# A change to a kernel

A Trainium2 kernel in Tile for eight cores. Each change is traced through the code before it is run; then its result is given, and at the end why.

## The inputs

From the reference program:

~~~python
D_MODEL = 1024
BATCH = 1
SEQ = 1024
DEPTH = 1
SSM_D_INNER = D_MODEL
SSM_HEAD_DIM = 64
SSM_HEADS = SSM_D_INNER // SSM_HEAD_DIM
SSM_GROUPS = 4
SSM_STATE = 128
SSM_CONV = 4
SSM_CHUNK = 128
SSM_CONV_DIM = SSM_D_INNER + 2 * SSM_GROUPS * SSM_STATE
ATT_D = D_MODEL
ATT_HEAD_DIM = 64
ATT_HEADS = ATT_D // ATT_HEAD_DIM
ATT_BLOCK = 128
RMS_EPS = 1e-6
IN_SPLITS = (SSM_D_INNER, SSM_CONV_DIM, SSM_HEADS, ATT_D, ATT_D, ATT_D, ATT_HEADS, ATT_D, D_MODEL, D_MODEL)
IN_COLS = SSM_D_INNER + SSM_CONV_DIM + SSM_HEADS + 4 * ATT_D + ATT_HEADS + 2 * D_MODEL
kernel_name = 'hybrid_ssd_fox_gated_merge'
_drawn_inputs = setup_float32
def setup_float32(seed: int = 0) -> dict:
    key = jax.random.key(0)
    ks = jax.random.split(key, 16)
    f32 = jnp.float32
    nl = DEPTH
    nrm = jax.random.normal
    x = nrm(ks[0], (BATCH, SEQ, D_MODEL), f32)
    pre_norm_g = 1.0 + 0.05 * nrm(ks[1], (nl, D_MODEL), f32)
    w_in = nrm(ks[2], (nl, D_MODEL, IN_COLS), f32) * D_MODEL ** -0.5
    conv_w = nrm(ks[3], (nl, SSM_CONV, SSM_CONV_DIM), f32) * SSM_CONV ** -0.5
    conv_b = 0.02 * nrm(ks[4], (nl, SSM_CONV_DIM), f32)
    dt0 = jnp.exp(jax.random.uniform(ks[5], (nl, SSM_HEADS), f32, minval=math.log(1e-3), maxval=math.log(1e-1)))
    dt_bias = dt0 + jnp.log(-jnp.expm1(-dt0))
    a_log = jnp.log(jax.random.uniform(ks[6], (nl, SSM_HEADS), f32, minval=1.0, maxval=16.0))
    d_skip = 1.0 + 0.1 * nrm(ks[7], (nl, SSM_HEADS), f32)
    ssm_norm_g = 1.0 + 0.05 * nrm(ks[8], (nl, SSM_D_INNER), f32)
    fgate_b = jax.random.uniform(ks[9], (nl, ATT_HEADS), f32, minval=1.0, maxval=4.0)
    w_branch_ssm = nrm(ks[10], (nl, SSM_D_INNER, D_MODEL), f32) * SSM_D_INNER ** -0.5
    w_branch_att = nrm(ks[11], (nl, ATT_D, D_MODEL), f32) * ATT_D ** -0.5
    w_out = nrm(ks[12], (nl, D_MODEL, D_MODEL), f32) * D_MODEL ** -0.5
    post_norm_g = 1.0 + 0.05 * nrm(ks[13], (nl, D_MODEL), f32)
    return {'x': x, 'pre_norm_g': pre_norm_g, 'w_in': w_in, 'conv_w': conv_w, 'conv_b': conv_b,
            'dt_bias': dt_bias, 'a_log': a_log, 'd_skip': d_skip, 'ssm_norm_g': ssm_norm_g,
            'fgate_b': fgate_b, 'w_branch_ssm': w_branch_ssm, 'w_branch_att': w_branch_att,
            'w_out': w_out, 'post_norm_g': post_norm_g}
def setup_float32(seed=0):
    import zlib
    import numpy as np
    out = dict(_drawn_inputs(seed))
    spreads = {}
    factors = {'conv_b': 2.977}
    for name, (base, spread) in spreads.items():
        noise = np.random.default_rng([zlib.crc32(name.encode()), seed]).standard_normal(out[name].shape)
        drawn = base * np.exp(spread * noise) if base else spread * noise
        out[name] = __import__('jax').numpy.asarray(drawn.astype(out[name].dtype))
    for name, factor in factors.items():
        out[name] = (out[name] * factor).astype(out[name].dtype)
    return out
def setup_inputs():
    return {k: jnp.asarray(v).astype(jnp.bfloat16) for k, v in setup_float32(0).items()}
~~~

## The kernel

This version passes the check below.

~~~python
import concourse.bass as bass
import concourse.tile as tile
from concourse import mybir
from concourse.libnrt import PhysicalAddress
from concourse.replica_groups import get_dma_mask_from_physical, logical_to_physical_core_id
F32 = mybir.dt.float32
BF = mybir.dt.bfloat16
ACT = mybir.ActivationFunctionType
ALU = mybir.AluOpType
AX = mybir.AxisListType
T = 1024
KT = 8
EPS = 1e-6
O_Z, O_XS, O_B, O_C, O_DT = 0, 1024, 2048, 2560, 3072
O_Q, O_K, O_V, O_F, O_ZA, O_GS, O_GA = 3088, 4112, 5136, 6160, 6176, 7200, 8224
def input_shard_spec():
    c8 = ("core_a", "core_b", "hbm")
    return {
        "dt_bias": (None, c8),
        "a_log": (None, c8),
        "d_skip": (None, c8),
        "fgate_b": (None, c8),
    }
class Ordered:
    def __init__(self, tc, engine):
        self._tc, self._engine = tc, engine
    def __getattr__(self, name):
        call = getattr(self._engine, name)
        def issue(*args, **kwargs):
            return self._tc.keep_in_program_order(call(*args, **kwargs))
        return issue
def kernel(tc: tile.TileContext, ins: dict, outs: list) -> None:
    nc = tc.nc
    pe, dve, act, pool, sp = (Ordered(tc, e) for e in (nc.tensor, nc.vector, nc.scalar, nc.gpsimd, nc.sync))
    win, out, x2 = ins["w_in"][0], outs[0], ins["x"][0]
    pid = nc.partition_id()
    grp = pid // 2
    groups = [list(range(8))]
    with (
        tc.sbuf_pool(name="sb", bufs=1) as sb,
        tc.psum_pool(name="ps", bufs=1) as ps,
    ):
        _n = [0]
        def S(shape, dt=BF, tag=None, bufs=1):
            _n[0] += 1
            return sb.tile(shape, dt, name=f"t{_n[0]}", tag=tag or f"t{_n[0]}", bufs=bufs)
        def P(tag, shape, dt):
            _n[0] += 1
            return ps.tile(list(shape), dt, name=f"p{_n[0]}", tag=tag, bufs=2)
        def P1(shape=(128, 512), dt=F32):
            return P("b1", shape, dt)
        def PM(shape=(128, 512), dt=F32):
            return P("mm", shape, dt)
        def P2(shape=(128, 1024), dt=F32):
            return P("b2", shape, dt)
        def load_cols(off, n, idx, width=None, tag=None):
            t = S([128, KT, width or n], tag=tag)
            sp.dma_start(out=t[:, :, 0:n], in_=win[:, bass.ds(idx * n + off, n)].rearrange("(k p) c -> p k c", p=128))
            return t
        xb = [S([128, 1024], BF, tag=f"pk{b}", bufs=2) for b in range(8)]
        rows_g = S([8, 128])
        rows = S([23, 128])
        act.dma_start(out=rows_g[:], in_=ins["pre_norm_g"][0].rearrange("(k p) -> k p", p=128))
        for b in range(8):
            sp.dma_start(out=xb[b][:], in_=x2[b * 128:(b + 1) * 128, :])
        wv = S([128, KT, 132])
        hp = S([128, 6])
        for i, off in enumerate((O_DT, O_F)):
            sp.dma_start(out=wv[:, :, 128 + 2 * i:130 + 2 * i], in_=win[:, bass.ds(pid * 2 + off, 2)].rearrange("(k p) c -> p k c", p=128))
        sp.dma_start(out=wv[:, :, 0:128], in_=win[:, bass.ds(pid * 128 + O_V, 128)].rearrange("(k p) c -> p k c", p=128))
        w_q = load_cols(O_Q, 128, pid, tag="w_q")
        for i, nm_ in enumerate(("dt_bias", "fgate_b", "a_log")):
            sp.dma_start(out=hp[:, 2 * i:2 * i + 2], in_=ins[nm_][0:1, :].to_broadcast([128, 2]))
        sp.dma_start(out=rows[0:8, :], in_=ins["ssm_norm_g"][0].rearrange("(k p) -> k p", p=128))
        for i, (off, idx) in enumerate([(0, pid), (1024, grp), (1536, grp)]):
            sp.dma_start(out=rows[8 + 4 * i:12 + 4 * i, :], in_=ins["conv_w"][0][:, bass.ds(idx * 128 + off, 128)])
            sp.dma_start(out=rows[20 + i:21 + i, :], in_=ins["conv_b"][0:1, bass.ds(idx * 128 + off, 128)])
        w_k = load_cols(O_K, 128, pid, tag="w_k")
        dsk16 = S([128, 1])
        for h in range(2):
            sp.dma_start(out=dsk16[h * 64:(h + 1) * 64, :], in_=ins["d_skip"][0:1, h:h + 1].to_broadcast([64, 1]))
        w_xs = load_cols(O_XS, 128, pid, tag="w_xs")
        w_B = load_cols(O_B, 128, grp, tag="w_B")
        w_C = load_cols(O_C, 128, grp, tag="w_C")
        w_z = load_cols(O_Z, 128, pid, tag="w_z")
        w_za = load_cols(O_ZA, 128, pid, tag="w_za")
        w_g = S([128, KT, 2048])
        for k in range(0, KT, 2):
            sp.dma_start(out=w_g[:, k:k + 2, :], in_=win[k * 128:(k + 2) * 128, O_GS:O_GS + 2048].rearrange("(k p) c -> p k c", p=128))
        w_bs = S([128, KT, 1024], tag="w_bs")
        w_ba = S([128, KT, 1024])
        for t, nm_ in ((w_bs, "w_branch_ssm"), (w_ba, "w_branch_att")):
            for k in range(0, KT, 4):
                sp.dma_start(out=t[:, k:k + 4, :], in_=ins[nm_][0][k * 128:(k + 4) * 128, :].rearrange("(k p) c -> p k c", p=128))
        x_own = [S([128, 512]) for _ in range(2)]
        pg_b = S([128, 512])
        for j in range(2):
            js = slice(j * 64, (j + 1) * 64)
            for c in range(2):
                sp.dma_start(out=x_own[c][js, :], in_=x2[bass.ds(pid * 64 + c * 512, 64), j * 512:(j + 1) * 512])
            sp.dma_start(out=pg_b[js, :], in_=ins["post_norm_g"][0:1, j * 512:(j + 1) * 512].to_broadcast([64, 512]))
        ident = S([128, 128])
        tri = S([128, 128])
        mask_qk = S([128, 128])
        mask_kq = S([128, 256])
        for t in (ident, tri, mask_qk, mask_kq):
            dve.memset(t[:], 0.0)
        pool.affine_select(out=ident[:], in_=ident[:], compare_op=ALU.not_equal, fill=1.0, base=0, pattern=[[-1, 128]], channel_multiplier=1)
        warm_w = S([128, 512])
        dve.memset(warm_w[:], 0.0)
        nhalf = S([128, 8], F32)
        dve.memset(nhalf[:], -0.5)
        warm = S([128, 1], F32)
        dve.memset(warm[:], 0.0)
        act.activation(warm[:], warm[:], ACT.Exp)
        onesf = S([128, 128], F32)
        dve.memset(onesf[:], 1.0)
        ones = S([128, 128])
        dve.memset(ones[:], 1.0)
        vx = S([128, 8, 2, 65])
        dve.memset(vx[:, :, :, 64], 1.0)
        lfp = S([128, 8, 2], F32)
        dve.memset(lfp[:, 0, :], 0.0)
        nfs = S([128, 2, 8, 4])
        dve.memset(nfs[:, :, :, 3], 1.0)
        nm = [S([128, 8, 4]) for _ in range(2)]
        for h in range(2):
            dve.memset(nm[h][:, :, 0:3], 1.0)
        raws = [S([128, 3 + T], tag=f"raw{i}") for i in range(3)]
        for r_ in raws:
            dve.memset(r_[:, 0:3], 0.0)
        QA = [S([128, T]) for _ in range(2)]
        KA = [S([128, T]) for _ in range(2)]
        ys_r = S([128, 8, 128])
        ya_r = [S([128, 8, 64]) for _ in range(2)]
        pw = PM()
        for _ in range(12):
            pe.matmul(pw[:], lhsT=warm_w[:, 0:128], rhs=warm_w[:], start=True, stop=True)
        hT = S([128, KT, T], tag="hT")
        ssx = S([128, 8], F32)
        rsx = S([128, 8], F32)
        junk_a = S([128, 1024], tag="junk")
        junk_v = S([128, 1024], tag="yt")
        smalls = S([128, 32], F32)
        def sq_a(b):
            act.activation(junk_a[:], xb[b][:], ACT.Square, accum_out=ssx[:, b:b + 1])
        def sq_v(b):
            dve.scalar_tensor_tensor(out=junk_v[:], in0=xb[b][:], scalar=1.0, in1=xb[b][:], op0=ALU.mult, op1=ALU.mult, accum_out=ssx[:, b:b + 1])
        def rstd(b):
            sl = slice(b, b + 2)
            dve.tensor_scalar(out=rsx[:, sl], in0=ssx[:, sl], scalar1=1024.0 * EPS, scalar2=None, op0=ALU.add)
            pool.tensor_tensor(out=rsx[:, sl], in0=rsx[:, sl], in1=nhalf[:, 0:2], op=ALU.pow)
        def scale(b):
            dve.tensor_scalar(out=xb[b][:], in0=xb[b][:], scalar1=rsx[:, b:b + 1], scalar2=32.0, op0=ALU.mult, op1=ALU.mult)
        def transposes(half, k, on_act):
            pt = (P1 if k % 2 else P2)((128, 512), BF)
            for j in range(4):
                pe.transpose(pt[:, j * 128:(j + 1) * 128], xb[half * 4 + j][:, k * 128:(k + 1) * 128], ident[:])
            dst = hT[:, k, half * 512:(half + 1) * 512]
            if on_act:
                act.activation(dst, pt[:], ACT.Copy, scale=smalls[:, k:k + 1])
            else:
                dve.tensor_scalar(out=dst, in0=pt[:], scalar1=smalls[:, k:k + 1], scalar2=None, op0=ALU.mult)
        u = S([128, 8, 4], F32)
        def vproj(b):
            pv = (PM if b % 2 else P1)()
            for k in range(KT):
                pe.matmul(pv[:, 0:132], lhsT=hT[:, k, b * 128:(b + 1) * 128], rhs=wv[:, k, :], start=(k == 0), stop=(k == KT - 1))
            act.copy(vx[:, b, :, 0:64], pv[:, 0:128].rearrange("p (h d) -> p h d", h=2))
            act.copy(u[:, b, :], pv[:, 128:132])
        def proj(w, half):
            p = PM()
            for k in range(KT):
                pe.matmul(p[:], lhsT=w[:, k, :], rhs=hT[:, k, half * 512:(half + 1) * 512], start=(k == 0), stop=(k == KT - 1))
            return p
        def qproj(half):
            sl = slice(half * 512, (half + 1) * 512)
            p = proj(w_q, half)
            act.activation(QA[0][0:64, sl], p[0:64, :], ACT.Copy, scale=0.125)
            dve.tensor_scalar(out=QA[1][0:64, sl], in0=p[64:128, :], scalar1=0.125, scalar2=None, op0=ALU.mult)
        def kproj(half):
            sl = slice(half * 512, (half + 1) * 512)
            p = proj(w_k, half)
            act.copy(KA[0][0:64, sl], p[0:64, :])
            dve.tensor_copy(KA[1][0:64, sl], p[64:128, :])
        sq_a(0)
        sq_v(1)
        rstd(0)
        sq_a(2)
        sq_v(3)
        rstd(2)
        psm = P1()
        pe.matmul(psm[:, 0:8], lhsT=rows_g[:], rhs=ident[0:8, 0:8], start=True, stop=True)
        act.copy(smalls[:, 0:8], psm[:, 0:8])
        sq_a(4)
        sq_a(5)
        for b in range(4):
            scale(b)
        rstd(4)
        for k in range(8):
            transposes(0, k, k % 2 == 0)
        sq_a(6)
        sq_v(7)
        rstd(6)
        scale(4)
        scale(5)
        for b in range(4):
            vproj(b)
        scale(6)
        scale(7)
        pool.affine_select(out=tri[:], in_=tri[:], compare_op=ALU.is_gt, fill=1.0, base=0, pattern=[[-1, 128]], channel_multiplier=1)
        for h in range(2):
            pool.memset(QA[h][64:67, :], 1.0)
        pool.affine_select(out=mask_qk[:], in_=mask_qk[:], compare_op=ALU.is_ge, fill=-1e30, base=0, pattern=[[-1, 128]], channel_multiplier=1)
        pool.affine_select(out=mask_kq[:], in_=mask_kq[:], compare_op=ALU.is_ge, fill=-1e30, base=-128, pattern=[[1, 256]], channel_multiplier=-1)
        trif = S([128, 128], F32)
        pool.tensor_copy(trif[:], tri[:])
        qproj(0)
        for k in range(8):
            transposes(1, k, k % 2 == 0)
        psm = PM()
        pe.matmul(psm[:, 0:23], lhsT=rows[:], rhs=ident[0:23, 0:23], start=True, stop=True)
        for b in range(4, 8):
            vproj(b)
        dve.tensor_copy(smalls[:, 8:31], psm[:, 0:23])
        dg = S([128, 12, 128])
        for i in range(12):
            pool.tensor_scalar(out=dg[:, i, :], in0=ident[:], scalar1=smalls[:, 16 + i:17 + i], scalar2=None, op0=ALU.mult)
        dsk = S([128, 1], F32)
        pool.tensor_copy(dsk[:], dsk16[:])
        dve.tensor_tensor(out=u[:], in0=u[:], in1=hp[:, 0:4].unsqueeze(1).to_broadcast([128, 8, 4]), op=ALU.add)
        ua = S([128, 32], F32)
        uf = u[:].rearrange("p b c -> p (b c)")
        act.activation(ua[:], uf, ACT.Abs)
        act.activation(ua[:], ua[:], ACT.Exp, scale=-1.0)
        aexp = S([128, 2], F32)
        act.activation(aexp[:], hp[:, 4:6], ACT.Exp)
        act.activation(ua[:], ua[:], ACT.Ln, bias=1.0)
        qproj(1)
        ua3 = ua[:].rearrange("p (b c) -> p b c", c=4)
        dt = S([128, 8, 2], F32)
        lf = S([128, 8, 2], F32)
        da = S([128, 8, 2], F32)
        dve.scalar_tensor_tensor(out=dt[:], in0=u[:, :, 0:2], scalar=0.0, in1=ua3[:, :, 0:2], op0=ALU.max, op1=ALU.add)
        dve.scalar_tensor_tensor(out=lf[:], in0=u[:, :, 2:4], scalar=0.0, in1=ua3[:, :, 2:4], op0=ALU.min, op1=ALU.subtract)
        for h in range(2):
            dve.tensor_scalar(out=da[:, :, h], in0=dt[:, :, h], scalar1=aexp[:, h:h + 1], scalar2=-1.0, op0=ALU.mult, op1=ALU.mult)
        def split(src, n, parts):
            res, cur = [], src
            for i in range(parts):
                hi = S([128, n])
                dve.tensor_copy(hi[:], cur)
                res.append(hi)
                if i + 1 < parts:
                    nxt = S([128, n], F32)
                    dve.tensor_tensor(out=nxt[:], in0=cur, in1=hi[:], op=ALU.subtract)
                    cur = nxt[:]
            return res
        daf = da[:].rearrange("p b h -> p (b h)")
        dtf = dt[:].rearrange("p b h -> p (b h)")
        d2 = split(daf, 16, 2)
        for b in range(1, 8):
            dve.tensor_tensor(out=lfp[:, b, :], in0=lfp[:, b - 1, :], in1=lf[:, b - 1, :], op=ALU.add)
        kproj(0)
        pcs = P1()
        for i in range(2):
            pe.matmul(pcs[:, 0:16], lhsT=tri[:], rhs=d2[i][:], start=(i == 0), stop=(i == 1))
        pf = P1()
        pe.matmul(pf[:, 0:16], lhsT=trif[:], rhs=lf[:].rearrange("p b h -> p (b h)"), start=True, stop=False)
        pe.matmul(pf[:, 0:16], lhsT=onesf[:], rhs=lfp[:].rearrange("p b h -> p (b h)"), start=False, stop=True)
        cs = S([128, 16], F32)
        dve.tensor_copy(cs[:], pcs[:, 0:16])
        nf = S([128, 16], F32)
        dve.tensor_scalar(out=nf[:], in0=pf[:, 0:16], scalar1=-1.0, scalar2=None, op0=ALU.mult)
        n3 = split(nf[:], 16, 3)
        for i in range(3):
            dve.tensor_copy(nfs[:, :, :, i], n3[i][:].rearrange("p (b h) -> p h b", h=2))
        kproj(1)
        seg = S([128, 2, T], F32, tag="seg")
        ecs = S([128, 2, T])
        te = S([128, 16], F32)
        dec = S([128, 16], F32)
        def decays(h, half):
            pb = P1()
            for c4 in range(4):
                c = half * 4 + c4
                for i in range(2):
                    pe.matmul(pb[:, c4 * 128:(c4 + 1) * 128], lhsT=d2[i][:, c * 2 + h:c * 2 + h + 1].to_broadcast([128, 128]), rhs=tri[:], start=(i == 0), stop=(i == 1))
            act.activation(ecs[:, h, half * 512:(half + 1) * 512], pb[:], ACT.Exp)
            for c4 in range(4):
                c = half * 4 + c4
                j = c * 2 + h
                dve.tensor_scalar(out=seg[:, h, c * 128:(c + 1) * 128], in0=pb[:, c4 * 128:(c4 + 1) * 128], scalar1=cs[:, j:j + 1], scalar2=0.0, op0=ALU.subtract, op1=ALU.min)
            ends = pb[:].rearrange("p (c l) -> p c l", l=128)[:, :, 127]
            cs_v = cs[:].rearrange("p (c h) -> p h c", h=2)[:, h, half * 4:(half + 1) * 4]
            dve.tensor_tensor(out=te[:].rearrange("p (c h) -> p h c", h=2)[:, h, half * 4:(half + 1) * 4], in0=ends, in1=cs_v, op=ALU.subtract)
            dve.tensor_copy(dec[:].rearrange("p (c h) -> p h c", h=2)[:, h, half * 4:(half + 1) * 4], ends)
        def frow(h):
            pr = P2()
            for b in range(8):
                pe.matmul(pr[64:68, b * 128:(b + 1) * 128], lhsT=nfs[:, h, b, :], rhs=ident[:], start=True, stop=True)
            act.copy(KA[h][64:68, :], pr[64:68, :])
        def raw(i, w, half):
            p = proj(w, half)
            act.copy(raws[i][:, 3 + half * 512:3 + (half + 1) * 512], p[:])
        conv = [S([128, T]) for _ in range(3)]
        xsT, BT, CT = conv
        def convs(i):
            for half in range(2):
                pc = P1()
                for j in range(4):
                    pe.matmul(pc[:], lhsT=dg[:, i * 4 + j, :], rhs=raws[i][:, j + half * 512:j + half * 512 + 512], start=(j == 0), stop=(j == 3))
                act.activation(conv[i][:, half * 512:(half + 1) * 512], pc[:], ACT.Silu, bias=smalls[:, 28 + i:29 + i])
        szT = S([128, T])
        szaT = S([128, T])
        def gateproj(w, o, half):
            p = proj(w, half)
            act.activation(o[:, half * 512:(half + 1) * 512], p[:], ACT.Silu)
        def maxpass(h, qb):
            p = P2()
            w = (qb + 1) * 128
            for c0 in range(0, w, 512):
                c1 = min(w, c0 + 512)
                last = c1 == w
                pe.matmul(p[:, c0:c1], lhsT=QA[h][0:67, qb * 128:(qb + 1) * 128], rhs=KA[h][0:67, c0:c1], start=True, stop=not last)
                if last:
                    pe.matmul(p[:, qb * 128:w], lhsT=ident[:], rhs=mask_qk[:], start=False, stop=True)
            dve.tensor_reduce(out=nm[h][:, qb, 3:4], in_=p[:, 0:w], op=ALU.max, axis=AX.X, negate=True)
        def maxrow(h):
            pm = P2()
            for b in range(8):
                pe.matmul(pm[64:68, b * 128:(b + 1) * 128], lhsT=nm[h][:, b, :], rhs=ident[:], start=True, stop=True)
            act.copy(QA[h][64:68, :], pm[64:68, :])
        steps = [(h, qb) for h in range(2) for qb in range(8)]
        def maxsteps(n):
            for _ in range(n):
                maxpass(*steps.pop(0))
        decays(0, 0)
        frow(0)
        raw(0, w_xs, 0)
        decays(0, 1)
        frow(1)
        raw(0, w_xs, 1)
        decays(1, 0)
        maxsteps(1)
        raw(1, w_B, 0)
        decays(1, 1)
        decay = S([128, 2, T], tag="dcy")
        maxsteps(1)
        raw(1, w_B, 1)
        act.activation(te[:], te[:], ACT.Exp)
        act.activation(dec[:], dec[:], ACT.Exp)
        for h in range(2):
            act.activation(decay[:, h, :], seg[:, h, :], ACT.Exp)
        w2 = S([128, 16], F32)
        dve.tensor_tensor(out=w2[:], in0=te[:], in1=dtf, op=ALU.mult)
        maxsteps(2)
        convs(0)
        maxsteps(1)
        raw(2, w_C, 0)
        maxsteps(1)
        ptx = P1((128, 1024), BF)
        for c in range(8):
            pe.transpose(ptx[:, c * 128:(c + 1) * 128], xsT[:, c * 128:(c + 1) * 128], ident[:])
        xdt = S([128, 16, 64], tag="w_xs")
        xde = S([128, 16, 64], tag="w_B")
        px3 = ptx[:].rearrange("p (c f) -> p c f", f=64)
        dve.tensor_tensor(out=xde[:], in0=px3, in1=w2[:].unsqueeze(2).to_broadcast([128, 16, 64]), op=ALU.mult)
        dve.tensor_tensor(out=xdt[:], in0=px3, in1=dtf.unsqueeze(2).to_broadcast([128, 16, 64]), op=ALU.mult)
        raw(2, w_C, 1)
        maxsteps(1)
        convs(1)
        maxsteps(1)
        convs(2)
        ptb = P1((128, 1024), BF)
        for c in range(8):
            pe.transpose(ptb[:, c * 128:(c + 1) * 128], BT[:, c * 128:(c + 1) * 128], ident[:])
        Bt = S([128, 1024], tag="w_C")
        act.copy(Bt[:], ptb[:])
        gateproj(w_z, szT, 0)
        G, CE = decay, ecs
        cbm = S([128, T], tag="w_q")
        for half in range(2):
            pcb = P1()
            for c4 in range(4):
                c = half * 4 + c4
                pe.matmul(pcb[:, c4 * 128:(c4 + 1) * 128], lhsT=BT[:, c * 128:(c + 1) * 128], rhs=CT[:, c * 128:(c + 1) * 128], start=True, stop=True)
            dve.tensor_tensor(out=cbm[:, half * 512:(half + 1) * 512].rearrange("p (c l) -> p c l", l=128), in0=pcb[:].rearrange("p (c l) -> p c l", l=128), in1=tri[:].unsqueeze(1).to_broadcast([128, 4, 128]), op=ALU.mult)
        for h in range(2):
            pool.tensor_tensor(out=CE[:, h, :], in0=CT[:], in1=ecs[:, h, :], op=ALU.mult)
        psts = [P1(), P1()]
        for c in range(8):
            pe.matmul(psts[c // 4][:, (c % 4) * 128:(c % 4 + 1) * 128], lhsT=Bt[:, c * 128:(c + 1) * 128], rhs=xde[:, 2 * c:2 * c + 2, :].rearrange("p a b -> p (a b)"), start=True, stop=True)
        prevf = S([128, 8, 128], F32, tag="seg")
        prevb = S([128, 8, 128], tag="w_k")
        dve.tensor_copy(prevf[:, 1, :], psts[0][:, 0:128])
        for c in range(2, 8):
            for h in range(2):
                hs = slice(h * 64, (h + 1) * 64)
                j = (c - 1) * 2 + h
                dve.scalar_tensor_tensor(out=prevf[:, c, hs], in0=prevf[:, c - 1, hs], scalar=dec[:, j:j + 1], in1=psts[(c - 1) // 4][:, (c - 1) % 4 * 128 + h * 64:(c - 1) % 4 * 128 + (h + 1) * 64], op0=ALU.mult, op1=ALU.add)
        maxrow(0)
        gateproj(w_z, szT, 1)
        for h in range(2):
            dve.tensor_tensor(out=G[:, h, :], in0=cbm[:], in1=decay[:, h, :], op=ALU.mult)
        maxsteps(2)
        gateproj(w_za, szaT, 0)
        maxsteps(2)
        gateproj(w_za, szaT, 1)
        act.copy(prevb[:, 1:8, :], prevf[:, 1:8, :])
        maxsteps(4)
        maxrow(1)
        with tc.collective(replica_groups=groups, shared_outs=[ys_r[:], ya_r[0][:], ya_r[1][:]], sems=3) as cc:
            hown = S([128, KT, 128], tag="raw0")
            for c in range(2):
                dve.tensor_copy(hown[:, :, c * 64:(c + 1) * 64], hT[:, :, bass.ds(pid * 64 + c * 512, 64)])
            tg = S([128, 16, 128], tag="tgate")
            def gate(q):
                p = PM()
                for j in range(4):
                    m = q * 4 + j
                    for k in range(KT):
                        pe.matmul(p[:, j * 128:(j + 1) * 128], lhsT=w_g[:, k, m * 128:(m + 1) * 128], rhs=hown[:, k, :], start=(k == 0), stop=(k == KT - 1))
                act.activation(tg[:, q * 4:(q + 1) * 4, :], p[:].rearrange("p (a b) -> p a b", b=128), ACT.Tanh, scale=0.5)
            oa = S([128, 8, 128])
            yaT = [S([128, 512], tag=f"ya{c}") for c in range(2)]
            Pk = {}
            pos = {}
            def scores(c, h, pr):
                p = P2()
                e0 = max(0, pr * 256 - c * 512)
                for i in range(2):
                    kb = 2 * pr + i
                    pe.matmul(p[:, i * 512 + e0:(i + 1) * 512], lhsT=KA[h][0:68, kb * 128:(kb + 1) * 128], rhs=QA[h][0:68, c * 512 + e0:(c + 1) * 512], start=True, stop=(kb < 4 * c))
                    if kb >= 4 * c:
                        d = i * 512 + e0
                        pe.matmul(p[:, d:d + 128 * (i + 1)], lhsT=ident[:], rhs=mask_kq[:, 128 * (1 - i):], start=False, stop=True)
                tag = pr + 2 * h if c == 0 else (pr + 4 * (1 - h))
                e = S([128, 1024], BF, tag=f"pk{tag}", bufs=2)
                act.activation(e[:].rearrange("p (i q) -> p i q", i=2)[:, :, e0:], p[:].rearrange("p (i q) -> p i q", i=2)[:, :, e0:], ACT.Exp)
                Pk[c, h, pr] = e
            def pv(c, h, qbs):
                if (c, h) not in pos:
                    pos[c, h] = P1((128, 4, 65))
                po = pos[c, h]
                for qb in qbs:
                    for kb in range(qb + 1):
                        o = (kb % 2) * 512 + (qb - 4 * c) * 128
                        pe.matmul(po[:, qb % 4, :], lhsT=Pk[c, h, kb // 2][:, o:o + 128], rhs=vx[:, kb, h, :], start=(kb == 0), stop=(kb == qb))
                if qbs[-1] % 4 < 3:
                    return
                rec = S([128, 4], F32, tag="rec", bufs=2)
                dve.reciprocal(rec[:], po[:, :, 64])
                dve.tensor_tensor(out=oa[:, 4 * c:4 * c + 4, h * 64:(h + 1) * 64], in0=po[:, :, 0:64], in1=rec[:].unsqueeze(2).to_broadcast([128, 4, 64]), op=ALU.mult)
            def send_att(c):
                pt = P1((128, 512), BF)
                for j in range(4):
                    pe.transpose(pt[:, j * 128:(j + 1) * 128], oa[:, 4 * c + j, :], ident[:])
                dve.tensor_tensor(out=yaT[c][:], in0=pt[:], in1=szaT[:, c * 512:(c + 1) * 512], op=ALU.mult)
                cc.remote_dma_broadcast_einops(ya_r[c][:], yaT[c][:], remote_sem=cc.sems[1 + c], rearrange="R p (S t) -> S p R t")
                cc.wait_inc(cc.sems[1 + c], 16, acquire=[ya_r[c][:]])
            yT = S([128, 8, 2, 64], tag="w_z")
            def ssd_out(half):
                py = P1()
                for h in range(2):
                    hs = slice(h * 64, (h + 1) * 64)
                    for c4 in range(4):
                        c = half * 4 + c4
                        o = py[hs, c4 * 128:(c4 + 1) * 128]
                        pe.matmul(o, lhsT=xdt[:, 2 * c + h, :], rhs=G[:, h, c * 128:(c + 1) * 128], start=True, stop=(c == 0))
                        if c > 0:
                            pe.matmul(o, lhsT=prevb[:, c, hs], rhs=CE[:, h, c * 128:(c + 1) * 128], start=False, stop=True)
                sl = slice(half * 512, (half + 1) * 512)
                yt = S([128, 512], tag="yt")
                dve.scalar_tensor_tensor(out=yt[:], in0=xsT[:, sl], scalar=dsk[:, 0:1], in1=py[:], op0=ALU.mult, op1=ALU.add)
                dve.tensor_tensor(out=yT[:, :, half, :], in0=yt[:].rearrange("p (s t) -> p s t", t=64), in1=szT[:, sl].rearrange("p (s t) -> p s t", t=64), op=ALU.mult)
            scores(0, 0, 0)
            scores(0, 0, 1)
            ssd_out(0)
            ssd_out(1)
            cc.remote_dma_broadcast_einops(ys_r[:], yT[:].rearrange("p s c t -> p (s c t)"), remote_sem=cc.sems[0], rearrange="R p (S t) -> S p R t")
            cc.wait_inc(cc.sems[0], 16, acquire=[ys_r[:]])
            scores(0, 1, 0)
            scores(0, 1, 1)
            gate(0)
            pv(0, 0, [0, 1, 2, 3])
            scores(1, 0, 0)
            pv(0, 1, [0, 1, 2, 3])
            scores(1, 0, 1)
            gate(1)
            send_att(0)
            scores(1, 0, 2)
            sq = S([128, 8, 128], tag="w_B")
            dve.tensor_tensor(out=sq[:], in0=ys_r[:], in1=ys_r[:], op=ALU.mult)
            pss = PM()
            for g in range(4):
                for i in range(2):
                    pe.matmul(pss[:, g:g + 1], lhsT=sq[:, 2 * g + i, :], rhs=ones[:, 0:1], start=(i == 0), stop=(i == 1))
            rg4 = S([128, 4], F32)
            dve.tensor_scalar(out=rg4[:], in0=pss[:, 0:4], scalar1=1.0 / 256, scalar2=EPS, op0=ALU.mult, op1=ALU.add)
            pool.tensor_tensor(out=rg4[:], in0=rg4[:], in1=nhalf[:, 0:4], op=ALU.pow)
            scores(1, 0, 3)
            pv(1, 0, [4, 5])
            rdg = S([128, 4, 128], tag="yt")
            for g in range(4):
                dve.tensor_scalar(out=rdg[:, g, :], in0=ident[:], scalar1=rg4[:, g:g + 1], scalar2=None, op0=ALU.mult)
            scores(1, 1, 0)
            rg = PM()
            for g in range(4):
                pe.matmul(rg[:, g * 128:(g + 1) * 128], lhsT=ones[:], rhs=rdg[:, g, :], start=True, stop=True)
            yn = S([128, 8, 128], tag="w_C")
            for r in range(8):
                dve.scalar_tensor_tensor(out=yn[:, r, :], in0=ys_r[:, r, :], scalar=smalls[:, 8 + r:9 + r], in1=rg[:, (r // 2) * 128:(r // 2 + 1) * 128], op0=ALU.mult, op1=ALU.mult)
            gate(2)
            scores(1, 1, 1)
            pv(1, 0, [6, 7])
            gate(3)
            scores(1, 1, 2)
            ms = S([128, 8, 128], tag="w_q")
            def ssm_branch(half):
                p = PM()
                for j in range(4):
                    m = half * 4 + j
                    for k in range(KT):
                        pe.matmul(p[:, j * 128:(j + 1) * 128], lhsT=w_bs[:, k, m * 128:(m + 1) * 128], rhs=yn[:, k, :], start=(k == 0), stop=(k == KT - 1))
                sl = slice(half * 4, (half + 1) * 4)
                dve.scalar_tensor_tensor(out=ms[:, sl, :], in0=tg[:, sl, :], scalar=1.0, in1=p[:].rearrange("p (a b) -> p a b", b=128), op0=ALU.add, op1=ALU.mult)
            scores(1, 1, 3)
            pv(1, 1, [4, 5])
            ssm_branch(0)
            pv(1, 1, [6, 7])
            send_att(1)
            w_o = []
            for k in range(KT):
                w_o.append(S([128, 1024], BF, tag=f"pk{k}", bufs=2))
                sp.dma_start(out=w_o[k][:], in_=ins["w_out"][0][k * 128:(k + 1) * 128, :])
            ssm_branch(1)
            dve.tensor_scalar(out=pg_b[:], in0=pg_b[:], scalar1=32.0, scalar2=None, op0=ALU.mult)
        of = [S([128, 512], tag=f"of{c}") for c in range(2)]
        def finish(c):
            mT = S([128, 8, 64], tag=f"mT{c}")
            ts = slice(c * 64, (c + 1) * 64)
            for half in range(2):
                p = PM((128, 4, 64))
                for j in range(4):
                    m = half * 4 + j
                    for k in range(KT):
                        pe.matmul(p[:, j, :], lhsT=w_ba[:, k, m * 128:(m + 1) * 128], rhs=ya_r[c][:, k, :], start=(k == 0), stop=(k == KT - 1))
                sl = slice(half * 4, (half + 1) * 4)
                dve.scalar_tensor_tensor(out=mT[:, sl, :], in0=tg[:, 8 + half * 4:12 + half * 4, ts], scalar=1.0, in1=p[:], op0=ALU.add, op1=ALU.mult)
                dve.tensor_tensor(out=mT[:, sl, :], in0=mT[:, sl, :], in1=ms[:, sl, ts], op=ALU.add)
            po = P1()
            for k in range(KT):
                for j in range(2):
                    pe.matmul(po[j * 64:(j + 1) * 64, :], lhsT=mT[:, k, :], rhs=w_o[k][:, j * 512:(j + 1) * 512], start=(k == 0), stop=(k == KT - 1))
            ss = S([128, 2], F32)
            rs = S([128, 1], F32)
            act.activation(junk_a[:, 0:512], po[:], ACT.Square, accum_out=ss[:, 0:1])
            for j in range(2):
                dve.tensor_copy(ss[j * 64:(j + 1) * 64, 1:2], ss[(1 - j) * 64:(2 - j) * 64, 0:1])
            dve.scalar_tensor_tensor(out=rs[:], in0=ss[:, 0:1], scalar=4096.0 * EPS, in1=ss[:, 1:2], op0=ALU.add, op1=ALU.add)
            pool.tensor_tensor(out=rs[:], in0=rs[:], in1=nhalf[:, 0:1], op=ALU.pow)
            t = S([128, 512], BF, tag="rc")
            dve.scalar_tensor_tensor(out=t[:], in0=po[:], scalar=rs[:, 0:1], in1=pg_b[:], op0=ALU.mult, op1=ALU.mult)
            dve.tensor_tensor(out=of[c][:], in0=t[:], in1=x_own[c][:], op=ALU.add)
        o_r = [S([128, 8, 512], tag=tag) for tag in ("hT", "w_bs")]
        with tc.collective(replica_groups=groups, shared_outs=[o_r[0][:], o_r[1][:]], sems=2) as cc:
            for c in range(2):
                finish(c)
                o2 = out[0][c * 512:(c + 1) * 512, :].rearrange("(r t) f -> t r f", t=64)
                for arm in tc.SwitchCoreId([mybir.EngineType.Pool, mybir.EngineType.SP]):
                    rank = arm.logical % 8
                    phys = logical_to_physical_core_id(arm.logical - rank, arm.node_id_4)
                    dst = PhysicalAddress.from_phys(phys, node_id=arm.node_id_4)
                    mask = get_dma_mask_from_physical(arm.pa.phys, phys)
                    cc.remote_dma(o_r[c][:, rank, :], of[c][:], remote_sem=cc.sems[c], pid=dst.pnc, routing_id=dst.rid, dma_engine_mask=mask)
                    if rank == 0:
                        arrivals = sum(
                            bin(get_dma_mask_from_physical(logical_to_physical_core_id(arm.logical + r, arm.node_id_4), phys)).count("1")
                            for r in range(8)
                        )
                        cc.wait_inc(cc.sems[c], arrivals, acquire=[o_r[c][:]])
                        for j in range(2):
                            nc.sync.dma_start(out=o2[:, :, j * 512:(j + 1) * 512], in_=o_r[c][j * 64:(j + 1) * 64, :, :])
~~~

## The check

Each version is built for the chip and then run in the instruction-level simulator with its race detector on. The run must end, and the outputs must be finite and agree with the reference within bounds. A version can fail by a data race, a semaphore race, a deadlock, NaN or inf, wrong values, a read of memory that it has not written, or a refusal by the build. The simulator fills memory that was never written with NaN and refuses most reads of bytes that still belong to an earlier tile. Tile gives a tile its slot at its first write; tiles of one tag take their slots in the order in which the code first writes them, while other ready work may be reordered; a deadlock over slots is found when the kernel is built. The race detector takes semaphore waits and drains, with what follows from them, as order. Queue order serves between TensorE's matmuls and transposes, except in the row-tile case below; on another engine it does not order a compute instruction's write after an earlier compute instruction's read, whatever the distance. It also counts as data races, when nothing orders them, two engines on one PSUM bank and 32-partition quadrant, reads included; two matmuls from different row tiles of one tiling mode into one bank and quadrant; and two Pool instructions in which different Q7 cores both read or both write the same 16 partitions, the cores being counted from each operand's start partition. A wait on an engine's compute instruction covers its earlier compute instructions. Most reads of SBUF or PSUM bytes last written under another tensor's name are refused, padding included.

## Change 1, to the kernel above

~~~diff
--- before.py
+++ after.py
@@ -134,8 +134,10 @@
         ys_r = S([128, 8, 128])
         ya_r = [S([128, 8, 64]) for _ in range(2)]
         pw = PM()
-        for _ in range(12):
-            pe.matmul(pw[:], lhsT=warm_w[:, 0:128], rhs=warm_w[:], start=True, stop=True)
+        def warm_up(n):
+            for _ in range(n):
+                pe.matmul(pw[:], lhsT=warm_w[:, 0:128], rhs=warm_w[:], start=True, stop=True)
+        warm_up(11)
         hT = S([128, KT, T], tag="hT")
         ssx = S([128, 8], F32)
         rsx = S([128, 8], F32)
@@ -182,7 +184,7 @@
             sl = slice(half * 512, (half + 1) * 512)
             p = proj(w_k, half)
             act.copy(KA[0][0:64, sl], p[0:64, :])
-            dve.tensor_copy(KA[1][0:64, sl], p[64:128, :])
+            act.copy(KA[1][0:64, sl], p[64:128, :])
         sq_a(0)
         sq_v(1)
         rstd(0)
@@ -192,6 +194,7 @@
         psm = P1()
         pe.matmul(psm[:, 0:8], lhsT=rows_g[:], rhs=ident[0:8, 0:8], start=True, stop=True)
         act.copy(smalls[:, 0:8], psm[:, 0:8])
+        warm_up(4)
         sq_a(4)
         sq_a(5)
         for b in range(4):
@@ -236,7 +239,6 @@
         aexp = S([128, 2], F32)
         act.activation(aexp[:], hp[:, 4:6], ACT.Exp)
         act.activation(ua[:], ua[:], ACT.Ln, bias=1.0)
-        qproj(1)
         ua3 = ua[:].rearrange("p (b c) -> p b c", c=4)
         dt = S([128, 8, 2], F32)
         lf = S([128, 8, 2], F32)
@@ -256,6 +258,7 @@
                     dve.tensor_tensor(out=nxt[:], in0=cur, in1=hi[:], op=ALU.subtract)
                     cur = nxt[:]
             return res
+        qproj(1)
         daf = da[:].rearrange("p b h -> p (b h)")
         dtf = dt[:].rearrange("p b h -> p (b h)")
         d2 = split(daf, 16, 2)
@@ -336,14 +339,14 @@
             for _ in range(n):
                 maxpass(*steps.pop(0))
         decays(0, 0)
-        frow(0)
         raw(0, w_xs, 0)
         decays(0, 1)
-        frow(1)
+        frow(0)
         raw(0, w_xs, 1)
         decays(1, 0)
         maxsteps(1)
         raw(1, w_B, 0)
+        frow(1)
         decays(1, 1)
         decay = S([128, 2, T], tag="dcy")
         maxsteps(1)
@@ -359,6 +362,9 @@
         maxsteps(1)
         raw(2, w_C, 0)
         maxsteps(1)
+        hown = S([128, KT, 128], tag="raw0")
+        for c in range(2):
+            dve.tensor_copy(hown[:, :, c * 64:(c + 1) * 64], hT[:, :, bass.ds(pid * 64 + c * 512, 64)])
         ptx = P1((128, 1024), BF)
         for c in range(8):
             pe.transpose(ptx[:, c * 128:(c + 1) * 128], xsT[:, c * 128:(c + 1) * 128], ident[:])
@@ -368,16 +374,16 @@
         dve.tensor_tensor(out=xde[:], in0=px3, in1=w2[:].unsqueeze(2).to_broadcast([128, 16, 64]), op=ALU.mult)
         dve.tensor_tensor(out=xdt[:], in0=px3, in1=dtf.unsqueeze(2).to_broadcast([128, 16, 64]), op=ALU.mult)
         raw(2, w_C, 1)
-        maxsteps(1)
+        maxsteps(2)
         convs(1)
-        maxsteps(1)
+        maxsteps(2)
         convs(2)
+        maxsteps(2)
         ptb = P1((128, 1024), BF)
         for c in range(8):
             pe.transpose(ptb[:, c * 128:(c + 1) * 128], BT[:, c * 128:(c + 1) * 128], ident[:])
         Bt = S([128, 1024], tag="w_C")
         act.copy(Bt[:], ptb[:])
-        gateproj(w_z, szT, 0)
         G, CE = decay, ecs
         cbm = S([128, T], tag="w_q")
         for half in range(2):
@@ -386,34 +392,33 @@
                 c = half * 4 + c4
                 pe.matmul(pcb[:, c4 * 128:(c4 + 1) * 128], lhsT=BT[:, c * 128:(c + 1) * 128], rhs=CT[:, c * 128:(c + 1) * 128], start=True, stop=True)
             dve.tensor_tensor(out=cbm[:, half * 512:(half + 1) * 512].rearrange("p (c l) -> p c l", l=128), in0=pcb[:].rearrange("p (c l) -> p c l", l=128), in1=tri[:].unsqueeze(1).to_broadcast([128, 4, 128]), op=ALU.mult)
+            if half == 0:
+                gateproj(w_z, szT, 0)
         for h in range(2):
             pool.tensor_tensor(out=CE[:, h, :], in0=CT[:], in1=ecs[:, h, :], op=ALU.mult)
+        maxrow(0)
+        maxsteps(1)
+        gateproj(w_z, szT, 1)
         psts = [P1(), P1()]
         for c in range(8):
             pe.matmul(psts[c // 4][:, (c % 4) * 128:(c % 4 + 1) * 128], lhsT=Bt[:, c * 128:(c + 1) * 128], rhs=xde[:, 2 * c:2 * c + 2, :].rearrange("p a b -> p (a b)"), start=True, stop=True)
         prevf = S([128, 8, 128], F32, tag="seg")
         prevb = S([128, 8, 128], tag="w_k")
         dve.tensor_copy(prevf[:, 1, :], psts[0][:, 0:128])
+        maxsteps(1)
         for c in range(2, 8):
             for h in range(2):
                 hs = slice(h * 64, (h + 1) * 64)
                 j = (c - 1) * 2 + h
                 dve.scalar_tensor_tensor(out=prevf[:, c, hs], in0=prevf[:, c - 1, hs], scalar=dec[:, j:j + 1], in1=psts[(c - 1) // 4][:, (c - 1) % 4 * 128 + h * 64:(c - 1) % 4 * 128 + (h + 1) * 64], op0=ALU.mult, op1=ALU.add)
-        maxrow(0)
-        gateproj(w_z, szT, 1)
+        gateproj(w_za, szaT, 0)
+        maxsteps(1)
+        gateproj(w_za, szaT, 1)
+        act.copy(prevb[:, 1:8, :], prevf[:, 1:8, :])
+        maxsteps(1)
         for h in range(2):
             dve.tensor_tensor(out=G[:, h, :], in0=cbm[:], in1=decay[:, h, :], op=ALU.mult)
-        maxsteps(2)
-        gateproj(w_za, szaT, 0)
-        maxsteps(2)
-        gateproj(w_za, szaT, 1)
-        act.copy(prevb[:, 1:8, :], prevf[:, 1:8, :])
-        maxsteps(4)
-        maxrow(1)
         with tc.collective(replica_groups=groups, shared_outs=[ys_r[:], ya_r[0][:], ya_r[1][:]], sems=3) as cc:
-            hown = S([128, KT, 128], tag="raw0")
-            for c in range(2):
-                dve.tensor_copy(hown[:, :, c * 64:(c + 1) * 64], hT[:, :, bass.ds(pid * 64 + c * 512, 64)])
             tg = S([128, 16, 128], tag="tgate")
             def gate(q):
                 p = PM()
@@ -476,20 +481,20 @@
                 dve.tensor_tensor(out=yT[:, :, half, :], in0=yt[:].rearrange("p (s t) -> p s t", t=64), in1=szT[:, sl].rearrange("p (s t) -> p s t", t=64), op=ALU.mult)
             scores(0, 0, 0)
             scores(0, 0, 1)
+            maxrow(1)
             ssd_out(0)
             ssd_out(1)
             cc.remote_dma_broadcast_einops(ys_r[:], yT[:].rearrange("p s c t -> p (s c t)"), remote_sem=cc.sems[0], rearrange="R p (S t) -> S p R t")
             cc.wait_inc(cc.sems[0], 16, acquire=[ys_r[:]])
             scores(0, 1, 0)
+            gate(0)
             scores(0, 1, 1)
-            gate(0)
             pv(0, 0, [0, 1, 2, 3])
             scores(1, 0, 0)
+            gate(1)
+            scores(1, 0, 1)
             pv(0, 1, [0, 1, 2, 3])
-            scores(1, 0, 1)
-            gate(1)
             send_att(0)
-            scores(1, 0, 2)
             sq = S([128, 8, 128], tag="w_B")
             dve.tensor_tensor(out=sq[:], in0=ys_r[:], in1=ys_r[:], op=ALU.mult)
             pss = PM()
@@ -499,23 +504,23 @@
             rg4 = S([128, 4], F32)
             dve.tensor_scalar(out=rg4[:], in0=pss[:, 0:4], scalar1=1.0 / 256, scalar2=EPS, op0=ALU.mult, op1=ALU.add)
             pool.tensor_tensor(out=rg4[:], in0=rg4[:], in1=nhalf[:, 0:4], op=ALU.pow)
+            scores(1, 0, 2)
+            gate(2)
             scores(1, 0, 3)
-            pv(1, 0, [4, 5])
             rdg = S([128, 4, 128], tag="yt")
             for g in range(4):
                 dve.tensor_scalar(out=rdg[:, g, :], in0=ident[:], scalar1=rg4[:, g:g + 1], scalar2=None, op0=ALU.mult)
             scores(1, 1, 0)
+            pv(1, 0, [4, 5])
             rg = PM()
             for g in range(4):
                 pe.matmul(rg[:, g * 128:(g + 1) * 128], lhsT=ones[:], rhs=rdg[:, g, :], start=True, stop=True)
             yn = S([128, 8, 128], tag="w_C")
             for r in range(8):
                 dve.scalar_tensor_tensor(out=yn[:, r, :], in0=ys_r[:, r, :], scalar=smalls[:, 8 + r:9 + r], in1=rg[:, (r // 2) * 128:(r // 2 + 1) * 128], op0=ALU.mult, op1=ALU.mult)
-            gate(2)
+            gate(3)
             scores(1, 1, 1)
             pv(1, 0, [6, 7])
-            gate(3)
-            scores(1, 1, 2)
             ms = S([128, 8, 128], tag="w_q")
             def ssm_branch(half):
                 p = PM()
@@ -525,60 +530,71 @@
                         pe.matmul(p[:, j * 128:(j + 1) * 128], lhsT=w_bs[:, k, m * 128:(m + 1) * 128], rhs=yn[:, k, :], start=(k == 0), stop=(k == KT - 1))
                 sl = slice(half * 4, (half + 1) * 4)
                 dve.scalar_tensor_tensor(out=ms[:, sl, :], in0=tg[:, sl, :], scalar=1.0, in1=p[:].rearrange("p (a b) -> p a b", b=128), op0=ALU.add, op1=ALU.mult)
+            scores(1, 1, 2)
+            ssm_branch(0)
             scores(1, 1, 3)
-            pv(1, 1, [4, 5])
-            ssm_branch(0)
-            pv(1, 1, [6, 7])
+            ssm_branch(1)
+            pv(1, 1, [4, 5, 6, 7])
             send_att(1)
             w_o = []
             for k in range(KT):
                 w_o.append(S([128, 1024], BF, tag=f"pk{k}", bufs=2))
                 sp.dma_start(out=w_o[k][:], in_=ins["w_out"][0][k * 128:(k + 1) * 128, :])
-            ssm_branch(1)
             dve.tensor_scalar(out=pg_b[:], in0=pg_b[:], scalar1=32.0, scalar2=None, op0=ALU.mult)
         of = [S([128, 512], tag=f"of{c}") for c in range(2)]
-        def finish(c):
-            mT = S([128, 8, 64], tag=f"mT{c}")
+        mT = [[S([128, 4, 64], tag=f"mT{c}{i}") for i in range(2)] for c in range(2)]
+        pos_o, rss = {}, {}
+        def att_branch(c, half):
+            p = PM((128, 4, 64))
+            for j in range(4):
+                m = half * 4 + j
+                for k in range(KT):
+                    pe.matmul(p[:, j, :], lhsT=w_ba[:, k, m * 128:(m + 1) * 128], rhs=ya_r[c][:, k, :], start=(k == 0), stop=(k == KT - 1))
             ts = slice(c * 64, (c + 1) * 64)
-            for half in range(2):
-                p = PM((128, 4, 64))
-                for j in range(4):
-                    m = half * 4 + j
-                    for k in range(KT):
-                        pe.matmul(p[:, j, :], lhsT=w_ba[:, k, m * 128:(m + 1) * 128], rhs=ya_r[c][:, k, :], start=(k == 0), stop=(k == KT - 1))
-                sl = slice(half * 4, (half + 1) * 4)
-                dve.scalar_tensor_tensor(out=mT[:, sl, :], in0=tg[:, 8 + half * 4:12 + half * 4, ts], scalar=1.0, in1=p[:], op0=ALU.add, op1=ALU.mult)
-                dve.tensor_tensor(out=mT[:, sl, :], in0=mT[:, sl, :], in1=ms[:, sl, ts], op=ALU.add)
-            po = P1()
+            t = mT[c][half]
+            dve.scalar_tensor_tensor(out=t[:], in0=tg[:, 8 + half * 4:12 + half * 4, ts], scalar=1.0, in1=p[:], op0=ALU.add, op1=ALU.mult)
+            dve.tensor_tensor(out=t[:], in0=t[:], in1=ms[:, half * 4:(half + 1) * 4, ts], op=ALU.add)
+        def out_proj(c):
+            po = pos_o[c] = P1()
             for k in range(KT):
                 for j in range(2):
-                    pe.matmul(po[j * 64:(j + 1) * 64, :], lhsT=mT[:, k, :], rhs=w_o[k][:, j * 512:(j + 1) * 512], start=(k == 0), stop=(k == KT - 1))
+                    pe.matmul(po[j * 64:(j + 1) * 64, :], lhsT=mT[c][k // 4][:, k % 4, :], rhs=w_o[k][:, j * 512:(j + 1) * 512], start=(k == 0), stop=(k == KT - 1))
             ss = S([128, 2], F32)
-            rs = S([128, 1], F32)
+            rs = rss[c] = S([128, 1], F32)
             act.activation(junk_a[:, 0:512], po[:], ACT.Square, accum_out=ss[:, 0:1])
             for j in range(2):
                 dve.tensor_copy(ss[j * 64:(j + 1) * 64, 1:2], ss[(1 - j) * 64:(2 - j) * 64, 0:1])
             dve.scalar_tensor_tensor(out=rs[:], in0=ss[:, 0:1], scalar=4096.0 * EPS, in1=ss[:, 1:2], op0=ALU.add, op1=ALU.add)
             pool.tensor_tensor(out=rs[:], in0=rs[:], in1=nhalf[:, 0:1], op=ALU.pow)
+        def post_norm(c):
             t = S([128, 512], BF, tag="rc")
-            dve.scalar_tensor_tensor(out=t[:], in0=po[:], scalar=rs[:, 0:1], in1=pg_b[:], op0=ALU.mult, op1=ALU.mult)
+            dve.scalar_tensor_tensor(out=t[:], in0=pos_o[c][:], scalar=rss[c][:, 0:1], in1=pg_b[:], op0=ALU.mult, op1=ALU.mult)
             dve.tensor_tensor(out=of[c][:], in0=t[:], in1=x_own[c][:], op=ALU.add)
         o_r = [S([128, 8, 512], tag=tag) for tag in ("hT", "w_bs")]
+        def send(cc, c):
+            o2 = out[0][c * 512:(c + 1) * 512, :].rearrange("(r t) f -> t r f", t=64)
+            for arm in tc.SwitchCoreId([mybir.EngineType.Pool, mybir.EngineType.SP]):
+                rank = arm.logical % 8
+                phys = logical_to_physical_core_id(arm.logical - rank, arm.node_id_4)
+                dst = PhysicalAddress.from_phys(phys, node_id=arm.node_id_4)
+                mask = get_dma_mask_from_physical(arm.pa.phys, phys)
+                cc.remote_dma(o_r[c][:, rank, :], of[c][:], remote_sem=cc.sems[c], pid=dst.pnc, routing_id=dst.rid, dma_engine_mask=mask)
+                if rank == 0:
+                    arrivals = sum(
+                        bin(get_dma_mask_from_physical(logical_to_physical_core_id(arm.logical + r, arm.node_id_4), phys)).count("1")
+                        for r in range(8)
+                    )
+                    cc.wait_inc(cc.sems[c], arrivals, acquire=[o_r[c][:]])
+                    for j in range(2):
+                        nc.sync.dma_start(out=o2[:, :, j * 512:(j + 1) * 512], in_=o_r[c][j * 64:(j + 1) * 64, :, :])
         with tc.collective(replica_groups=groups, shared_outs=[o_r[0][:], o_r[1][:]], sems=2) as cc:
-            for c in range(2):
-                finish(c)
-                o2 = out[0][c * 512:(c + 1) * 512, :].rearrange("(r t) f -> t r f", t=64)
-                for arm in tc.SwitchCoreId([mybir.EngineType.Pool, mybir.EngineType.SP]):
-                    rank = arm.logical % 8
-                    phys = logical_to_physical_core_id(arm.logical - rank, arm.node_id_4)
-                    dst = PhysicalAddress.from_phys(phys, node_id=arm.node_id_4)
-                    mask = get_dma_mask_from_physical(arm.pa.phys, phys)
-                    cc.remote_dma(o_r[c][:, rank, :], of[c][:], remote_sem=cc.sems[c], pid=dst.pnc, routing_id=dst.rid, dma_engine_mask=mask)
-                    if rank == 0:
-                        arrivals = sum(
-                            bin(get_dma_mask_from_physical(logical_to_physical_core_id(arm.logical + r, arm.node_id_4), phys)).count("1")
-                            for r in range(8)
-                        )
-                        cc.wait_inc(cc.sems[c], arrivals, acquire=[o_r[c][:]])
-                        for j in range(2):
-                            nc.sync.dma_start(out=o2[:, :, j * 512:(j + 1) * 512], in_=o_r[c][j * 64:(j + 1) * 64, :, :])
+            att_branch(0, 0)
+            att_branch(0, 1)
+            out_proj(0)
+            att_branch(1, 0)
+            post_norm(0)
+            att_branch(1, 1)
+            send(cc, 0)
+            out_proj(1)
+            post_norm(1)
+            send(cc, 1)
~~~

### Trace

1. Hunks in the diff's order.
 - `pw` (tag mm): 12 warm-up matmuls become 11, with `warm_up(4)` after the `psm` copy.
 - `kproj`: the `KA[1][0:64]` copy goes from DVE to ACT.
 - `qproj(1)` moves behind `split`.
 - `frow(0)` and `frow(1)` (tag b2, `KA[h][64:68]`) move later.
 - `hown` (tag raw0) is written before `ptx`, outside the collective.
 - `maxsteps` is redistributed; `maxrow(0)`, `gateproj` and the `G` products move; `maxrow(1)` moves behind `scores(0,0,1)`.
 - Inside the collective, `scores`, `gate`, `pv` and `ssm_branch` are reordered (tags b1, mm, b2, pk0..7).
 - `finish` is split into `att_branch`, `out_proj` and `post_norm`, and the loop code after it becomes `send`; `mT` becomes four tiles.

2. Does the later `warm_up(4)` collide over a slot? `pw = PM()` is the first mm tile. Before the second call only `psm = P1()` is written, in b1. The next mm tile is in `vproj(1)`'s branch `PM if b % 2`, which has the other slot; `vproj(3)` needs pw's slot, and its last accessor, the fourth extra matmul, lies earlier on TensorE. `warm_w` is written by memset long before. Closed.

3. `act.copy(KA[1][0:64, sl], p[64:128, :])`: is it legal? The source is PSUM, which ScalarE reads, and the destination is bf16 SBUF. Input starts at partition 64 and output at 0, 64 rows each, whole quadrants. The Trainium skill on PSUM lists ScalarE as a reader for any dtype at element alignment. The same shift stands on DVE in `qproj`; for ACT the skill gives no rule against it, and its SBUF page describes each operand by its own start address and a common channel count. Two ACT reads of `p` also leave no second engine reading `p`. A small remainder of doubt stays about the shift.

4. `qproj(1)` after `dt`, `lf`, `da`: DVE in program order now does `dt` first, which waits on the Ln of `ua`, an ACT instruction ahead of `qproj(1)`'s ACT copy. The inputs of Ln come from `u`, filled by `vproj`. No dependency points forward, so no cycle.

5. Who writes `KA[h][64:67]` before `maxpass` reads `KA[h][0:67]`? The first `maxsteps(1)` follows `decays(1, 0)`; its step is (0,0). `frow(0)` stands after `decays(0, 1)`, before it. Running the counts: 1, 1, 2, 1, 1 gives 6 by the `hown` line; then 2, 2, 2 gives 12; then 1 after `maxrow(0)`, 1 after `prevf[:, 1]`, 1 between the `w_za` halves, 1 before `G`: 16, equal to `len(steps)`. Step 8, the first with h=1, falls in the `maxsteps(2)` after `convs(1)`; `frow(1)` is after `raw(1, w_B, 0)`, far before. Row 67 is not read by `maxpass`.

6. Does `maxrow(0)` see all of `nm[0]`? Steps 0..7 are done at count 8, before `convs(1)`; `maxrow(0)` comes after count 12. It overwrites `QA[0][64:68]` after all h=0 passes, with ones in three rows and the negated maximum in the fourth. `scores(0,0,*)` read `QA[0][0:68]` later. `maxrow(1)` comes after count 16 and before `scores(0, 1, 0)`, the first reader of `QA[1][67]`. Both reads are covered.

7. `hown` in raw0: is raws[0] still needed? Its readers are the matmuls of `convs(0)`, halves 0 and 1, and `convs(0)` stands before `raw(2, w_C, 0)`. Writes to `hown` come after, so Tile's release precedes the slot grant. Both c trips write 64 columns each, all 128, so `gate` reads only bytes under this name. `hT` was filled by `transposes(1, k)`; no later write to it occurs before `o_r[0]`.

8. PSUM between `psts = [P1(), P1()]` and the end of the `prevf` chain: both b1 slots are held, the first until its last read at c = 4. The inserted lines are `maxsteps(1)` (b2); `gateproj(w_z, szT, 1)` stands before, and the w_za calls after, in mm. No b1 request lies inside. In the `pcb` loop the inserted `gateproj` uses mm too. DVE's `cbm` for half 0 precedes, so nothing waits forward.

9. SBUF tags: `prevf` in seg follows the decay exponentials; `cbm` in w_q follows `qproj(1)`; `G` is formed in place from `cbm` and `decay` before `ssd_out(0)`; `ms` in w_q is first written in `ssm_branch(0)`, after `cbm`'s last read in `G`. `yT` in w_z follows both w_z projections. All release by earlier lines.

10. `pv` readers: `pv(0,1)` after `scores(0,1,1)`; `pv(1,0,[4,5])` needs kb up to 5, pr 2, issued earlier; `[6,7]` needs pr 3, issued earlier; `pv(1,1,[4,5,6,7])` follows all four. Between `[4,5]` and `[6,7]` only `rg`, `gate(3)` (mm) and `scores(1,1,1)` (b2) occur, so the open b1 tile blocks nobody. pk0: xb[0], Pk(0,0,0), Pk(1,1,0) in xb's slot, then `w_o[0]` in Pk(0,0,0)'s slot, free after `pv(0,0)`. pk4: `w_o[4]` takes xb[4]'s place behind Pk(1,0,0). Can two mm tiles block? Order gate(0), gate(1), pss, gate(2), rg, gate(3), ssm(0), ssm(1): each is read by ACT or DVE before the line that needs its slot two places on.

11. Remote waits: sems[0], [1], [2] keep their increments of 16 and their order. Does `send_att(1)` after `ssm_branch(1)` close a circle across cores? `ssm_branch` needs `ys_r`, sent before, and no core's `ys_r` send waits on sems[2]. `rg4`'s Pool pow follows `send_att(0)`, whose inputs (`pv(0,0)`, `pv(0,1)`, `szaT`) do not need it. No circle.

12. Tail: `mT[c][i]` is [128,4,64], 4 x 512 B, equal to the former 2 x 1024 B. `out_proj` reads `mT[c][k // 4][:, k % 4, :]`: k=0 gives half 0 j 0; k=3 half 0 j 3; k=7 half 1 j 3, matching m = half*4+j. `pos_o[0]` in b1 is held through `post_norm(0)`, while mm serves `att_branch(1,*)`; `out_proj(1)` can take the other b1 slot. `t` in rc is read by the `of[0]` add before the second. ACT's Square and DVE's later read share po's bank but are one tensor's accesses, serialized by Tile.

13. `send(cc, 0)` after `att_branch(1, 1)`: `of[0]` is written by `post_norm(0)`; `ya_r[1]` was acquired in the first collective. Rank 0's wait for sems[0] needs only the other ranks' c=0 sends, which need nothing from rank 0's c=1 work. `o_r[1]` in w_bs follows `ssm_branch(1)`, the last w_bs reader. Each sem has its own count.

14. Weighing: no fault was met. The riskiest new access is the early `hown` write into raw0, closed by `convs(0)` reading raws[0] earlier in the code; next is the ACT copy from partitions 64 to 0. The forecast is that the version passes.

Verdict before the run: it passes the check (chance of passing: 88 in 100).

### Result

The version passed the check.

## Why change 1 passed

A near version read memory that it had not written, or went out of bounds:

~~~text
concourse.bass_interp.WorkerFailure: Worker process crashed during simulation: 1 (exit code 1), 2 (exit code 1), 3 (exit code 1), 4 (exit code 1), 5 (exit code 1), 6 (exit code 1), 7 (exit code 1), 8 (exit code 1)
Worker 1 raised RuntimeError: Attempt to read data for sbuf tensor t40_207 (id: 45) accessed memory that's partially uninitialized
(The other workers' errors are in this exception's `raised`, and on stderr.)
~~~

From that version to this one:

~~~diff
--- before.py
+++ after.py
@@ -379,5 +379,5 @@
         maxsteps(2)
         convs(2)
-        maxsteps(1)
+        maxsteps(2)
         ptb = P1((128, 1024), BF)
         for c in range(8):
~~~

The place that could most easily have broken is the redistribution of `maxsteps`. `maxrow(1)` reads `nm[1][:, b, :]` for b = 0 to 7, four columns each. The memset writes only `nm[h][:, :, 0:3]`; column 3 of each block comes solely from one `maxpass`. So all 16 entries of `steps` must be popped before `maxrow(1)`.

In this version the calls add up: 1+1+2+1+1 = 6, then 2+2+2 = 12, then 1+1+1+1 = 16. The line that completes it is `maxsteps(2)` after `convs(2)`.

The near version has `maxsteps(1)` there, so 15 steps. The last, (1, 7), is never issued, and `nm[1][:, 7, 3:4]` stays unwritten. Counting the `S` calls, `nm` takes names t39 and t40, so the message's `t40_207` is `nm[1]`. "Partially uninitialized" fits: three ones written, one column not. The reading instruction is likely the matmul of `maxrow(1)` at b = 7, which the message does not name.

The rule, from the check's text and the message, is that a version can fail by a read of never-written memory, as the near version did. Within the tile, Tile's ordering cannot supply a write that the code never issues.

On a chip. No chip run of this version is shown, and a pass in the simulator leaves that open.

The trace in hindsight. The forecast was right. Step 5 decided it: it ran the counts 6, 12 and 16 and compared them with `len(steps)`; step 6 placed `maxrow(1)` after count 16. Recounted, both hold, as do the pk and mm slot orders in step 10 and the 4 x 512 B in step 12. Step 13 is inexact in two points that leave its conclusion standing. `arrivals` sums over `r in range(8)`, so rank 0's own send is counted as well as the others'. On the other ranks `post_norm(0)` follows the DVE work of `att_branch(1, 0)`, which needs `ya_r[1]` and so rank 0's `send_att(1)`; that send comes before rank 0's wait, so no circle closes. The result settles step 3's doubt for the build and simulator only: `act.copy(KA[1][0:64, sl], p[64:128, :])` was accepted and gave values within bounds. Step 14 named the early `hown` write as riskiest; the near version shows the step count was the nearer danger, though step 5 had closed it. No step rested on left-out lines.

To carry over. When calls that drain a shared work list, such as `maxsteps(n)`, are redistributed, add up all the counts against the list's length, and check that each consumer comes after the entries it reads.
